# A change to a kernel

A Trainium2 kernel in raw Bass. Each change is traced through the code before it is run; then its result is given, and at the end why.

## The inputs

From the reference program:

~~~python
D_MODEL = 1024
BATCH = 1
SEQ = 128
DEPTH = 2
DEC_BATCH = 1
DEC_SEQ = 512
PAST_LEN = 256
GRID_W = 64
MIX_WIDTH = D_MODEL
ATT_WIDTH = MIX_WIDTH // 2
CONV_WIDTH = MIX_WIDTH - ATT_WIDTH
N_ATT_HEADS = 4
V_HEAD_DIM = ATT_WIDTH // N_ATT_HEADS
QK_HEAD_DIM = V_HEAD_DIM // 2
N_CONV_GROUPS = 8
CONV_K = 3
ROPE_BASE = 10000.0
D_FF = 2816
N_EXPERTS = 8
TOP_K = 2
D_FF_EXPERT = 1408
N_DENSE = (DEPTH + 1) // 2
N_MOE = DEPTH // 2
N_MOD = 6
Q_BLOCK = 128
NORM_EPS = 1e-6
IN_COLS = 3 * ATT_WIDTH + 3 * CONV_WIDTH
kernel_name = 'hybrid_diffattn_shortconv_prefix_dit_step'
_drawn_inputs = setup_inputs
def setup_inputs(seed: int = 0) -> dict:
    key = jax.random.key(seed)
    ks = jax.random.split(key, 21)
    f32 = jnp.float32
    def nrm(k, shape, s):
        return jax.random.normal(k, shape, f32) * s
    return {
        'x_prompt': nrm(ks[0], (BATCH, SEQ, D_MODEL), 1.0),
        'x_sample': nrm(ks[1], (DEC_BATCH, DEC_SEQ, D_MODEL), 1.0),
        'cache_k': nrm(ks[2], (DEC_BATCH, DEPTH, PAST_LEN, N_ATT_HEADS, 2, QK_HEAD_DIM), 1.0),
        'cache_v': nrm(ks[3], (DEC_BATCH, DEPTH, PAST_LEN, N_ATT_HEADS, V_HEAD_DIM), 1.0),
        'c': nrm(ks[4], (DEC_BATCH, D_MODEL), 1.0),
        'c_ctx': nrm(ks[5], (D_MODEL,), 1.0),
        'w_ada': nrm(ks[6], (DEPTH, D_MODEL, N_MOD * D_MODEL), 0.5 * D_MODEL ** -0.5),
        'b_ada': nrm(ks[7], (DEPTH, N_MOD * D_MODEL), 0.01),
        'norm_mix_g': 1.0 + nrm(ks[8], (DEPTH, D_MODEL), 0.02),
        'norm_ffn_g': 1.0 + nrm(ks[9], (DEPTH, D_MODEL), 0.02),
        'w_in': nrm(ks[10], (DEPTH, D_MODEL, IN_COLS), D_MODEL ** -0.5),
        'lambda_qk': nrm(ks[11], (DEPTH, 4, QK_HEAD_DIM), 0.1),
        'subln_g': 1.0 + nrm(ks[12], (DEPTH, V_HEAD_DIM), 0.02),
        'conv_w': nrm(ks[13], (DEPTH, CONV_K, CONV_WIDTH), CONV_K ** -0.5),
        'w_out': nrm(ks[14], (DEPTH, MIX_WIDTH, D_MODEL), MIX_WIDTH ** -0.5),
        'w_gu_dense': nrm(ks[15], (N_DENSE, D_MODEL, 2 * D_FF), D_MODEL ** -0.5),
        'w_down_dense': nrm(ks[16], (N_DENSE, D_FF, D_MODEL), D_FF ** -0.5),
        'w_router': nrm(ks[17], (N_MOE, D_MODEL, N_EXPERTS), D_MODEL ** -0.5),
        'w_gu_moe': nrm(ks[18], (N_MOE, N_EXPERTS, D_MODEL, 2 * D_FF_EXPERT), D_MODEL ** -0.5),
        'w_down_moe': nrm(ks[19], (N_MOE, N_EXPERTS, D_FF_EXPERT, D_MODEL), D_FF_EXPERT ** -0.5),
        'final_g': 1.0 + nrm(ks[20], (D_MODEL,), 0.02),
    }
def setup_inputs(seed=0):
    import zlib
    import numpy as np
    out = dict(_drawn_inputs(seed))
    spreads = {}
    factors = {'norm_mix_g': 2.804,
     'norm_ffn_g': 3.576,
     'subln_g': 24.885,
     'final_g': 8.812,
     'cache_k': 8.0,
     'cache_v': 8.0}
    for name, (base, spread) in spreads.items():
        noise = np.random.default_rng([zlib.crc32(name.encode()), seed]).standard_normal(out[name].shape)
        drawn = base * np.exp(spread * noise) if base else spread * noise
        out[name] = __import__('jax').numpy.asarray(drawn.astype(out[name].dtype))
    for name, factor in factors.items():
        out[name] = (out[name] * factor).astype(out[name].dtype)
    return out
~~~

## The kernel

This version passes the check below. Parts that the changes do not touch are left out, as marked.

~~~python
from contextlib import ExitStack
import concourse.bass as bass
from concourse import mybir
P = 128
D = 1024
KB = D // P
CTX, LAT, PAST = 128, 512, 256
T = CTX + LAT
HALF = T // 2
TA = T + 4
TT = T // P
NKEY = LAT + PAST
# ... lines 13 to 15 left out
HEADS, QK, VH = 4, 64, 128
CONV_BLOCKS = 4
# ... lines 18 to 40 left out
SEGMENTS = [(0, slice(0, CTX), slice(0, CTX), 0), (0, slice(CTX, HALF), slice(CTX, HALF), 1),
            (1, slice(0, HALF), slice(HALF, T), 1)]
TOKENS_OF = [(slice(0, CTX), 0), (slice(CTX, T), 1)]
# ... lines 44 to 116 left out
def mingle(items, groups, counts, allowed, quads={}):
    steps = [(g, k) for g in groups for k in range(KB)]
    at, done = {items.index(item): [row] for item, row in quads.items()}, 0
    for i, count in enumerate(counts):
# ... lines 121 to 129 left out
    for i, item in enumerate(items):
# ... lines 131 to 143 left out
for _c, (_kind, _j) in enumerate(IN_KINDS):
# ... lines 145 to 148 left out
IN_COUNTS = {"k": (0, 0, 0, 0), "q": (0, 0, 0, 0), "v": (0, 2, 1, 2), "gc": (1, 2, 1, 2), "xin": (1, 1, 1, 1),
             "gb": (1, 0, 0, 0), "turn": (0, 0, 0, 0)}
IN_SEQ[0] = mingle(IN_SEQ[0], range(3, 5), [IN_COUNTS[_kind][_j] for _kind, _j in IN_SEQ[0]], lambda i: True,
                   {("k", 1): ("ada", "rows", 2, 0), ("q", 1): ("ada", "rows", 2, 1), ("q", 2): ("ada", "turn", 2, 0)})
def numbered(seq):
    out, c = [], 0
    for item in seq:
        has = item[0] == "unit" and UNIT[item[2]][2] or item[0] not in ("turn", "unit", "ada")
        out.append((item, c if has else None))
        c += has
    return out, c
def blocks_of(seq):
    at, count, out = {}, 0, []
    for item in seq:
        key = item if item[0] == "ada" else (item[1], UNIT[item[2]][1])
        if key not in at:
            at[key] = count
            count += 1
        out.append(at[key])
    return out, count
IN_ITEMS = {l: numbered(IN_SEQ[l]) for l in range(LAYERS)}
DENSE_ITEMS = numbered(DENSE)
DENSE_BLOCKS = blocks_of(DENSE)
PAD, ROT = {}, {}
def plan():
    at, n, q, g = {}, 0, 0, 0
    for l in range(LAYERS):
        items, chunks = IN_ITEMS[l]
        steps = [("ada", 0, len(ADA_FIRST), 5)] if l == 0 else []
        steps += [("norm1", 0, l, l), ("in", chunks, len(items), len(items)),
                 ("sub", 0, HEADS, None), ("out", OUT_CH, OUT_CH, OUT_CH), ("norm2", 0, 1, 1)]
        if l % 2 == 0:
            steps += [("ffn", DENSE_ITEMS[1], len(DENSE), DENSE_BLOCKS[1])]
        else:
            steps += [("route", 0, 3 + TT, 3 + TT),
                      ("ffn", MAIN_N, MAIN_Q, MAIN_G)]
        for name, dn, dq, dg in steps:
            if dg is None:
                ROT[l], PAD[l] = g % 4, 1
                dg = 1
            at[l, name] = (n, q, g)
            n, q, g = n + dn, q + dq, g + dg
    return at
AT = plan()
NORM_AT = [(0, ADA_FIRST.index(("norm", 0, 0)), ADA_BLOCK["norm", 0]), AT[0, "norm2"], AT[1, "norm1"],
           AT[1, "norm2"]]
SPREAD_AT = [ADA_FIRST.index(("spread", 0, 0))]
ROWS_AT = [AT[0, "ada"][1] + ADA_FIRST.index(("rows", 0, 0))] + [
# ... lines 197 to 204 stand in the diff
def hybrid_step(nc, xT, condT, ada_w, in_w, out_w, gu_w, down_w, router_w, b_ada, g_mix, g_ffn, g_fin, lam_qk,
                subln, conv_w, kcT, vc, cos, sin, ident, iota, below, moe_down_w, y, newk, newv):
    with ExitStack() as ctx:
        def sb(name, shape, dt=F32, c=ctx):
            return c.enter_context(nc.sbuf_tensor(name, shape, dt))
        def sem(name):
            return ctx.enter_context(nc.semaphore(name))
        x = sb("x", [P, KB, T])
        with ExitStack() as ops:
            a_hi = sb("a_hi", [P, KB, TA], F32R, c=ops)
            a_lo = sb("a_lo", [P, KB, T], F32R, c=ops)
        yab = sb("yab", [P, 2, TT, D])
        yab_end = sb("yab_end", [P, KB * (TA - T)])
        ht = yab[:, 0]
        hraw = yab[:, 1].rearrange("p a b -> p (a b)").rearrange("p (k t) -> p k t", k=KB)
        raw = sb("raw", [P, RAW, CHUNK])
        w_hi = sb("w_hi", [P, SPLIT, CHUNK], F32R)
        w_lo = sb("w_lo", [P, SPLIT, CHUNK], F32R)
        with ExitStack() as cat_h:
            cc_hi = sb("cc_hi", [P, CONV_BLOCKS, T], F32R, c=cat_h)
        st = sb("st", [P, 2, T])
        tt = sb("tt", [P, 2, T])
        sq = sb("sq", [P, 2, T])
        ss = sb("ss", [P, T])
        diag = sb("diag", [P, TT, P])
        rms = sb("rms", [P, HEADS, TT])
        eps = sb("eps", [P, 1])
        cos_s = sb("cos_s", [P, LAT])
        sin_s = sb("sin_s", [P, LAT])
        ones = sb("ones", [P, P])
        idn = sb("idn", [P, P])
        cond = sb("cond", [P, KB, 2])
        cs = sb("cs", [P, KB, 32])
        fold = sb("fold", [P, 8])
        four_sum = sb("four_sum", [P, EXPERTS])
        pick = sb("pick", [P, 3])
        bada = sb("bada", [P, LAYERS, 6 * KB])
        mods = sb("mods", [P, LAYERS, 6 * KB, 2])
        gains = sb("gains", [P, LAYERS, 2, KB, 2])
        gmix = sb("gmix", [P, LAYERS, KB])
        gffn = sb("gffn", [P, LAYERS, KB])
        gfin = sb("gfin", [P, KB])
        tsum = sb("tsum", [P, TT])
        trms = sb("trms", [P, TT])
        tok_u = sb("tok_u", [P, TT], U32)
        no_slot = sb("no_slot", [P, EXPERTS * CAP // P], U32)
        slot_rows = sb("slot_rows", [P, ST, EXPERTS], U32)
        cond_f = sb("cond_f", [P, ST])
# ... lines 253 to 260 left out
        convw = sb("convw", [P, LAYERS, 3, CONV_BLOCKS])
        nbias = sb("nbias", [P, 4])
        rsum = sb("rsum", [P, HEADS, TT, 2])
        rinv = sb("rinv", [P, 2])
        cmix = sb("cmix", [P, 2])
        ssq = sb("ssq", [P, HEADS, TT])
        reps = sb("reps", [P, HEADS, TT])
# ... lines 268 to 294 left out
        with ExitStack() as mix:
            with ExitStack() as cat_a:
                ca_hi = sb("ca_hi", [P, HEADS, T], F32R, c=cat_a)
                ca_lo = sb("ca_lo", [P, HEADS, T], F32R, c=cat_a)
            kT = sb("kT", [P, HEADS, KCOLS], c=mix)
            qT = sb("qT", [P, HEADS, T], c=mix)
            vtok = sb("vtok", [P, KT, HEADS * VH], c=mix)
            with ExitStack() as vs:
                vT = sb("vT", [P, HEADS, T], c=vs)
            pr = sb("pr", [P, 2, 2, NKEY], c=mix)
            with ExitStack() as cat_c:
                cc_lo = sb("cc_lo", [P, CONV_BLOCKS, T], F32R, c=cat_c)
            gcx = sb("gcx", [P, CONV_BLOCKS, T], c=mix)
            pT = sb("pT", [P, 2, NKEY], c=mix)
            ada_raw = sb("ada_raw", [P, QUAD, D], c=mix)
        ada_acc = ada_raw[:, 2:4, :]
        att = ada_raw[:].rearrange("p a b -> p (a b)")[:, 0:HEADS * T].rearrange("p (h t) -> p h t", h=HEADS)
        lq = pr[:].rearrange("p a b c -> p (a b c)")[:, HEADS * T:].rearrange("p (l c) -> p l c", l=LAYERS)
# ... lines 313 to 333 left out
            before = sb("before", [P, TT + 1, EXPERTS], c=moe)
# ... lines 335 to 359 left out
        def cat_operand(k):
            return (ca_hi[:, k, :], ca_lo[:, k, :]) if k < HEADS else (cc_hi[:, k - HEADS, :], cc_lo[:, k - HEADS, :])
# ... lines 362 to 364 left out
        def turned_weights(l):
            return ps[:, (ROT[l] + 3) % 4].rearrange("p b c -> p (b c)")[:, 0:NKEY]
        def outputs(l):
            return ps[:, (ROT[l] + 3) % 4, 1, NKEY - 512:512].rearrange("p (a b) -> p a b", a=2)
# ... lines 369 to 407 left out
        ahi_done = sem("ahi_done")
# ... lines 409 to 413 left out
        conv_ready = sem("conv_ready")
# ... lines 415 to 428 left out
        att_ready = sem("att_ready")
# ... lines 430 to 505 left out
        operand = {}
        for l in range(LAYERS):
            for what, k in (("h1", KB), ("cat", KB), ("h2", KB), ("act", 2 * FB if l % 2 == 0 else 0)):
                if l % 2 and what == "h2":
                    k = 0
                operand[l, what] = count
                count += k
        @block.sync
        def _(sp):
# ... lines 515 to 540 left out
            for l in range(LAYERS):
                w = 0
                for item, c in IN_ITEMS[l][0]:
# ... lines 544 to 546 left out
                    if c == RAW:
# ... lines 548 to 550 left out
                        else:
                            sp.wait_ge(pv_done, l * NS)
# ... lines 553 to 561 left out
                sp.dma_start(newk[l], kT[:, :, 0:CTX]).then_inc(k_out, 16)
                sp.wait_ge(vt_ready, 4 * (l + 1))
                sp.dma_start(newv[l], vT[:, :, 0:CTX]).then_inc(v_out, 16)
# ... lines 565 to 573 left out
                if l % 2 == 0:
                    sp.wait_ge(alo_done, operand[l, "cat"] + KB)
# ... lines 576 to 580 left out
                else:
# ... lines 582 to 586 left out
                    def store_tokens(shared=()):
                        for t in range(TT):
                            for hf in range(2):
                                four, toks = slice(4 * hf, 4 * hf + 4), slice(t * P, (t + 1) * P)
                                if t in shared and hf == 1:
                                    sp.wait_ge(yblk_act, shared.index(t) + 1)
# ... lines 593 to 606 left out
                    sp.wait_ge(alo_done, operand[l, "cat"] + KB)
# ... lines 608 to 615 left out
                    for t in (0, 1, 3, 4, 2):
                        if t in ROWS_BY_POOL:
                            sp.wait_ge(ht_pool, ROWS_BY_POOL.index(t) + 1)
                        else:
                            sp.wait_ge(ht_dve, ROWS_BY_DVE.index(t) + 1)
# ... lines 621 to 649 left out
        def _(pe):
# ... lines 651 to 663 left out
            def project_out(l, opnd):
                n0, q0, g0 = AT[l, "out"]
                order = [4, 5, 6, 7, 0, 1, 2, 3]
                for c in range(2, OUT_CH):
                    pe.wait_ge(lo_done, n0 + c + 1)
                    open_block(g0 + c)
                    for j, k in enumerate(order):
# ... lines 671 to 749 left out
            for l in range(LAYERS):
                if l == 0:
                    n0, q0, g0 = AT[l, "ada"]
                    pe.wait_ge(cs_ready, 1)
                    for kind, grp, q in ADA_FIRST:
                        spread_done = (kind, grp, q) in ADA_FIRST[ADA_FIRST.index(("spread", 0, 0)) + 1:]
# ... lines 756 to 773 left out
                def scores(*ms):
                    todo = []
                    for m in ms:
                        if m >= 2 * NS:
                            continue
                        if m >= 3:
                            pe.wait_ge(exp_done, 2 * l * NS + m - 2)
                        nk = STEPS[m // 2][3]
                        todo += [(c0, m, min(nk, c0 + 512), min(nk, c0 + 512) == nk) for c0 in range(0, nk, 512)]
                    for c0, m, c1, last in sorted(todo):
                        h, t, k0, nk = STEPS[m // 2]
# ... lines 785 to 791 left out
                two_blocks([(n0, g0), (n0 + 1, g0 + 1)], operand[l, "h1"], 2 * l if l else None)
                for b, (item, c) in enumerate(IN_ITEMS[l][0]):
# ... lines 794 to 832 left out
                def weigh_values(i):
                    h, t, k0, nk = STEPS[i]
                    pe.wait_ge(pt_ready, l * NS + i + 1)
# ... lines 836 to 846 left out
                def first_chunks(cs_, j0, j1):
                    for j in range(j0, j1):
                        k = order[j]
                        pe.wait_ge(alo_done, operand[l, "cat"] + j + 1)
# ... lines 851 to 855 left out
                for i, (h, t, k0, nk) in enumerate(STEPS):
# ... lines 857 to 859 left out
                    if i == NS - 1:
                        pe.wait_ge(exp_done, 2 * (l + 1) * NS - 2)
                        pe.wait_ge(lo_done, on0 + 1)
                        first_chunks([0], 0, HEADS)
                    pe.wait_ge(comb_done, l * NS + i + 1)
                    if i > 0:
                        pe.wait_ge(pt_ready, l * NS + i)
                    if i > 1:
                        pe.wait_ge(att_ready, l * NS + i - 1)
# ... lines 869 to 875 left out
                pe.wait_ge(att_ready, l * NS + NS - 1)
                weigh_values(NS - 1)
                pe.wait_ge(exp_done, 2 * (l + 1) * NS)
                pe.wait_ge(lo_done, on0 + 2)
                first_chunks([1], 0, HEADS)
                for h in range(HEADS):
                    pe.wait_ge(att_norm, HEADS * l + h + 1)
                    if h >= 2:
                        pe.wait_ge(alo_done, operand[l, "cat"] + HEADS + h - 1)
# ... lines 885 to 888 left out
                    if h:
                        first_chunks([0, 1], HEADS + h - 1, HEADS + h)
                first_chunks([0, 1], KB - 1, KB)
                project_out(l, operand[l, "cat"])
                n0, q0, g0 = AT[l, "ffn"]
                if l % 2 == 0:
                    two_blocks([(n0, g0), (n0 + 1, g0 + 1)], operand[l, "h2"], 2 * l + 1)
                    for i, (item, c) in enumerate(DENSE_ITEMS[0]):
# ... lines 897 to 914 left out
                        for pos, k in pieces:
                            if down and b == 2 * FB:
                                pe.wait_ge(alo_done, operand[l, "act"] + half * FB + k + 1)
# ... lines 918 to 921 left out
                else:
# ... lines 923 to 1028 left out
                    def scatter_on(g, t, hf, hi_count):
                        for part, ready in ((ey_hi, ahi_done), (ey_lo, alo_done)):
# ... lines 1031 to 1037 left out
                    def turn_tokens(g, pooled=(), warm_up=0):
                        for t in range(TT):
# ... lines 1040 to 1042 left out
                            if t in pooled:
                                pe.wait_ge(pool_scaled, pooled.index(t) + 1)
# ... lines 1045 to 1055 left out
                    def main_expert(part):
                        oo = operand[l, "act"]
# ... lines 1058 to 1112 left out
                    def expert(u, it, now):
                        nn, qq, gg = mn + u * UNIT_CH, mq + u * len(EXPERT), mg + u * EXPERT_BLOCKS
                        oo = operand[l, "act"] + u * EXPERT_OPERANDS
# ... lines 1116 to 1157 left out
                    with pe.If(pe.value_load(most_i[0:1, 0:1], min_val=0, max_val=EXPERTS) < 1):
                        main_expert(MAIN[len(START):])
                        lg = g0 + MAIN_G
                        last_lo = operand[l, "act"] + LO_BASE[-1]
# ... lines 1162 to 1177 left out
                    with pe.Else():
# ... lines 1179 to 1181 left out
                        pe.wait_ge(alo_done, operand[l, "act"] + GENERAL * EXPERT_OPERANDS)
# ... lines 1183 to 1190 left out
        def _(act):
            def split_hi(n, q, it=0, pern=0, perq=0):
# ... lines 1193 to 1196 left out
                nc.scalar.activation(w_hi[:, s, :], raw[:, n % RAW, :], ACT.Copy).then_inc(hi_done, 1)
# ... lines 1198 to 1211 left out
            def keep_rstd():
                act.wait_ge(mm_done, SPREAD_AT[0] + 1)
                nc.scalar.activation(rstd, ps[:, NORM_AT[0][2] % 4, :, 0:HALF], ACT.Copy).then_inc(rstd_ready, 1)
# ... lines 1215 to 1219 left out
            def gained(i, kb):
                l, which = i // 2, i % 2
                if kb == 0:
                    act.wait_ge(mod_ready, i + 1)
                    nc.scalar.activation(a_hi[:, :, T:T + 2], mods[:, l, 3 * which * KB:(3 * which + 1) * KB, :], ACT.Copy)
                if i:
                    act.wait_ge(x_new, KB * (i - 1) + kb + 1)
                for toks, c in TOKENS_OF:
                    ins = nc.scalar.activation(a_hi[:, kb, toks], x[:, kb, toks], ACT.Copy,
                                               scale=gains[:, l, which, kb, c:c + 1])
                ins.then_inc(ahi_done, 1)
            def gained_raw(kb):
# ... lines 1232 to 1234 left out
                for toks, c in TOKENS_OF:
                    ins = nc.scalar.activation(hraw[:, kb, toks], x[:, kb, toks], ACT.Copy,
# ... lines 1237 to 1242 left out
            def take_rows(grp, g0):
                nc.scalar.activation(mrow, ps[:, (g0 + ADA_BLOCK["rows", grp]) % 4, 0, 0:QCOLS], ACT.Copy)\
# ... lines 1245 to 1248 left out
            for l in range(LAYERS):
                if l == 0:
# ... lines 1251 to 1255 left out
                    act.wait_ge(mm_done, ROWS_FIRST[1] + 1)
                    take_rows(0, g0)
                    keep_rstd()
                    act.wait_ge(mm_done, q0 + ADA_FIRST.index(("turn", 0, 0)) + 1)
                    act.wait_ge(mm_done, ROWS_FIRST[3] + 1)
                    take_rows(1, g0)
                    split_hi(0, 0)
                    split_hi(1, 0)
                    for kb in range(KB):
                        gained(0, kb)
                else:
                    keep_root(2 * l)
                n0, q0, g0 = AT[l, "in"]
                for b, (item, c) in enumerate(IN_ITEMS[l][0]):
                    kind, j = item[0], item[1]
                    if c is not None:
                        split_hi(n0 + c + 2, q0 + b)
                    if kind in ("k", "q", "v", "gc"):
                        buf = {"k": kT, "q": qT, "v": vT, "gc": gcx}[kind]
                        act.wait_ge(in_scaled, IN_CH * l + c + 1)
                        biased(buf[:, j, 0:T], ACT.Identity, c % 8, QK ** -0.5 if kind == "q" else 1.0)\
                            .then_inc({"k": kq_raw, "q": kq_raw, "v": vt_ready, "gc": gcx_ready}[kind], 1)
                if l == 0:
                    act.wait_ge(tok_set, 1)
                    nc.scalar.activation(tok[:, :, 0], tokf[:], ACT.Copy).then_inc(tok_hi, 1)
                act.wait_ge(lam_sum, LAYERS)
                nc.scalar.activation(lexp[:, l, :], lsum[:, l, :], ACT.Exp).then_inc(lam_exp, 1)
                act.wait_ge(v_out, 16 * (l + 1))
                act.wait_ge(mm_done, q0 + IN_SEQ[l].index(("turn", 3)) + 1)
                def exponentials(m):
                    i, s = m // 2, m % 2
                    nk = STEPS[i][3]
                    act.wait_ge(max_done, 2 * l * NS + m + 1)
                    if i >= 2:
                        act.wait_ge(tr_done, l * NS + i - 1)
                    nc.scalar.activation(pr[:, i % 2, s, 0:nk], score_rows(l, m)[:, 0:nk], ACT.Exp,
                                         bias=nbias[:, m % 4:m % 4 + 1],
                                         accum_out=rsum[:, STEPS[i][0], STEPS[i][1], s:s + 1])\
                        .then_inc(exp_done, 1)
                def take_tail(i):
                    nk = STEPS[i][3]
                    if i >= 2:
                        act.wait_ge(pv_done, l * NS + i - 1)
                    if nk > 512:
                        act.wait_ge(tr_tail, TAILS * l + tails(i))
                        nc.scalar.activation(pT[:, i % 2, 512:nk], turned_weights(l)[:, 512:nk], ACT.Copy).then_inc(pt_tail, 1)
                def take_transposed(i):
                    nk = STEPS[i][3]
                    act.wait_ge(tr_done, l * NS + i + 1)
# ... lines 1305 to 1311 stand in the diff
                for i in range(NS):
                    exponentials(2 * i)
                    if i >= 1:
                        take_tail(i - 1)
# ... lines 1316 to 1327 stand in the diff
                square_head(HEADS - 1)
                act.wait_ge(att_ms, l + 1)
                nc.scalar.activation(rms[:], ssq[:], ACT.Sqrt, scale=1.0 / VH).then_inc(att_root, 1)
                n0, q0, g0 = AT[l, "sub"]
                for h in range(HEADS):
                    act.wait_ge(mm_done, q0 + h + 1)
                    if h == 0:
                        act.wait_ge(k_out, 16 * (l + 1))
                    flat = ps[:, (ROT[l] + (3, 0)[h % 2]) % 4].rearrange("p b c -> p (b c)")
                    nc.scalar.activation(ca_hi[:, h, :], flat[:, 0:T], ACT.Copy, scale=subgs[:, l:l + 1])\
                        .then_inc(ahi_done, 1)
                n0, q0, g0 = AT[l, "out"]
                for c in range(OUT_CH):
                    if l == 0 or c < OUT_CH - 2:
                        split_hi(n0 + c + 2, q0 + c)
                    square(2 * l + 1, c)
                    if l == 0:
                        gained(1, c)
                    else:
                        gained_raw(c)
                if l == 0:
                    keep_root(1)
                else:
                    root(3, D)
                n0, q0, g0 = AT[l, "ffn"]
                if l % 2 == 0:
                    for i, (item, c) in enumerate(DENSE_ITEMS[0]):
                        if c is not None:
                            split_hi(n0 + c + 2, q0 + i)
                        if item[0] == "ada":
                            continue
                        u = item[1]
                        _, b, _, end, _ = UNIT[item[2]]
                        if not end:
                            continue
                        f, ff = b // 2, u * FB + b // 2
                        if b >= 2 * FB:
                            if u == 1 and b > 2 * FB:
                                square(2, b - 2 * FB - 1)
                                gained(2, b - 2 * FB - 1)
                        elif b % 2 == 0:
                            act.wait_ge(gate_scaled, ff + 1)
                            biased(st[:, f % 2, :], ACT.Silu, 2 * (ff % 4)).then_inc(silu_done, 1)
                        else:
                            act.wait_ge(t_done, ff + 1)
                            nc.scalar.activation(act_hi[:, f, :], tt[:, f % 2, :], ACT.Copy).then_inc(ahi_done, 1)
                else:
                    rn, rq, rg = AT[l, "route"]
                    act.wait_ge(mm_done, rq + 1)
                    nc.scalar.activation(lgT[:, T:T + 2], ps[:, rg % 4, 1, HALF:HALF + 2], ACT.Copy)
                    nc.scalar.activation(lgT[:, 0:T].rearrange("p (a b) -> p a b", a=2), ps[:, rg % 4, :, 0:HALF],
                                         ACT.Copy).then_inc(lgT_ready, 1)
                    act.wait_ge(rms_ready, 1)
                    for b, t in ((3, 1), (4, 2)):
                        act.wait_ge(mm_done, rq + b + 1)
                        nc.scalar.activation(ht[:, t, :].rearrange("p (a b) -> p a b", a=2), ps[:, (rg + b) % 4], ACT.Copy,
# ... lines 1384 to 1387 left out
                    nc.scalar.activation(grouped[:, :, :, 0], gates[:], ACT.Copy).then_inc(gates_hi, 1)
                    def slots_of(slot, u, i):
                        rows = slice(0, ROWS[i])
                        nc.scalar.activation(selT[rows, u, i, 0:512], ps[rows, slot, 0, :], ACT.Copy)
                        nc.scalar.activation(selT[rows, u, i, 512:T], ps[rows, slot, 1, 0:T - 512], ACT.Copy)
                        nc.scalar.activation(gsl[rows, u, i, :], ps[rows, slot, 1, 256:258], ACT.Copy)\
                            .then_inc(selT_ready, 1)
                    def gathered(slot, i, rows_, size):
                        nc.scalar.activation(
                            rows_[:, 4 * i:4 * i + 4, 0, :].rearrange("p (a k) c -> p a k c", a=2),
                            ps[:, slot, :, 0:2 * size].rearrange("p a (k c) -> p a k c", k=2), ACT.Copy)\
                            .then_inc(ahi_done, 1)
                    def last_outputs_hi():
                        for hf in range(2):
                            for st_ in range(ST):
                                rows, cols = slice(0, ROWS[st_]), slice(512 * hf, 512 * (hf + 1))
                                act.wait_ge(ey_scaled, ST * hf + st_ + 1)
                                nc.scalar.activation(ey_hi[rows, st_, cols], ey[rows, st_, cols], ACT.Copy)\
                                    .then_inc(ahi_done, 1)
                    def scale_rows(t, src):
                        act.wait_ge(rinv_ready, t + 1)
                        nc.scalar.activation(yab[:, 0, t, :].rearrange("p (a b) -> p a b", a=2), src, ACT.Copy,
                                             scale=trms[:, t:t + 1]).then_inc(rows_scaled, 1)
                    def token_roots(seeded=(), pooled=()):
# ... lines 1412 to 1415 left out
                        for t in range(TT):
                            if t >= 2 and t - 2 not in pooled:
                                scale_rows(t - 2, source(t - 2))
                            if t in seeded:
                                act.wait_ge(mm_done, q0 + MAIN_Q + LAST_ORDER.index((t, 1)) + 1)
# ... lines 1421 to 1430 left out
                    def outputs_hi(g, u):
                        for st_ in range(ST):
                            rows = slice(0, ROWS[st_])
                            nc.scalar.activation(ey_hi[rows, st_, :].rearrange("p (a b) -> p a b", a=2),
                                                 ps[rows, (g + st_) % 4], ACT.Copy,
                                                 scale=gslot[rows, u, st_:st_ + 1]).then_inc(ahi_done, 1)
                    def main_expert(part):
                        before_q = 0
                        for kind, e, i, q, g, c in part:
# ... lines 1440 to 1454 left out
                            elif kind == "comb":
# ... lines 1456 to 1458 left out
                                nc.scalar.activation(yab[:, 0, i, :], yab[:, 0, i, :], ACT.Copy, scale=g1[:, i:i + 1])\
                                    .then_inc(weighed, 1)
                            elif kind == "gu" and i % 2 == 0:
                                act.wait_ge(mm_done, q0 + q + 1)
                                act.wait_ge(t_done, FC0 + done - 2)
                                nc.scalar.activation(st[:, f % 2, 0:some], ps[:, slot, 0, some:2 * some], ACT.Copy)\
                                    .then_inc(gate_part, 1)
                            elif kind == "xt":
# ... lines 1467 to 1470 left out
                                nc.scalar.activation(x_tok[:, i, :].rearrange("p (a b) -> p a b", a=2), ps[:, slot],
                                                     ACT.Copy).then_inc(xt_done, 1)
                                if i == TT - 1 and part is MAIN:
                                    split_hi(n0, q0)
                            elif kind == "gu":
# ... lines 1476 to 1478 left out
                                if f:
                                    nc.scalar.activation(ea[:, f - 1, 0:some], tt[:, (f - 1) % 2, 0:some], ACT.Copy)\
                                        .then_inc(ahi_done, 1)
                                act.wait_ge(mm_done, q0 + q + 1)
                                nc.scalar.activation(tt[:, f % 2, CAP:CAP + some], ps[:, slot, 0, some:2 * some], ACT.Copy)\
                                    .then_inc(up_part, 1)
                                if f == FB - 1:
                                    act.wait_ge(t_done, FC0 + done)
                                    nc.scalar.activation(ea[:, f, 0:some], tt[:, f % 2, 0:some], ACT.Copy)\
                                        .then_inc(ahi_done, 1)
                                    if e == LAST_E:
                                        nc.scalar.activation(warm[:], eps[:], ACT.Sqrt)
                            elif kind == "down" and i == FB - 1:
                                if e < LAST_E:
# ... lines 1493 to 1495 left out
                                    nc.scalar.activation(ey[:, 0, :].rearrange("p (a b) -> p a b", a=2), ps[:, slot],
                                                         ACT.Copy).then_inc(ey_ready, 1)
                                else:
# ... lines 1499 to 1501 left out
                                    nc.scalar.activation(ey[0:some, 1, :].rearrange("p (a b) -> p a b", a=2),
                                                         ps[BASE:BASE + some, (g0 + g + 1) % 4], ACT.Copy)\
# ... lines 1504 to 1506 left out
                    def expert(u, it, now):
# ... lines 1508 to 1510 left out
                        for j, (kind, i, b, c) in enumerate(EXPERT):
# ... lines 1512 to 1520 left out
                            elif kind == "gu" and i % 2 == 0:
# ... lines 1522 to 1524 left out
                                nc.scalar.activation(st[:, f % 2, 0:CAP], ps[:, slot, 0, CAP:2 * CAP], ACT.Copy)\
                                    .then_inc(gate_part, 1)
                            elif kind == "gu":
# ... lines 1528 to 1531 left out
                                if f:
                                    nc.scalar.activation(ea[:, f - 1, 0:CAP], tt[:, (f - 1) % 2, 0:CAP], ACT.Copy)\
                                        .then_inc(ahi_done, 1)
                                act.wait_ge(mm_done, qq + j + 1 + perq * now)
                                nc.scalar.activation(tt[:, f % 2, CAP:2 * CAP], ps[:, slot, 0, CAP:2 * CAP], ACT.Copy)\
                                    .then_inc(up_part, 1)
                                if f == FB - 1:
                                    act.wait_ge(t_done, ff + f + 1 + 2 * FB * now)
                                    nc.scalar.activation(ea[:, f, 0:CAP], tt[:, f % 2, 0:CAP], ACT.Copy).then_inc(ahi_done, 1)
# ... lines 1541 to 1549 left out
                    with act.If(act.value_load(most_i[0:1, 0:1], min_val=0, max_val=EXPERTS) < 1):
                        main_expert(MAIN)
                        token_roots(SEEDED, POOLED)
                        for t in SHARED:
                            act.wait_ge(mm_done, q0 + MAIN_Q + 2 * TT + t + 1)
                            for kb in range(4, KB):
                                ins = nc.scalar.activation(x[:, kb, t * P:(t + 1) * P],
                                                           ps[:, (g0 + MAIN_G + TT + t) % 4, 1, (kb - 4) * P:(kb - 3) * P],
                                                           ACT.Copy, scale=gfin[:, kb:kb + 1])
                            ins.then_inc(yblk_act, 1)
                    with act.Else():
# ... lines 1561 to 1563 left out
                        for t in range(TT):
                            act.wait_ge(hst_in[t % 2], 16 * (t // 2 + 1))
                            nc.scalar.activation(ht_hi[:, t, :], hst[:, t % 2, :], ACT.Copy).then_inc(hst_hi, 1)
# ... lines 1567 to 1573 left out
        def _(pool):
# ... lines 1575 to 1650 left out
            def load_modulation(groups):
                for grp in groups:
                    for k in range(KB):
                        m = KB * (grp - 3) + k
                        if grp == groups[0] and k < 2:
                            if grp == 3:
                                pool.wait_ge(mm_done, ROWS_AT[2] + 1)
                            else:
                                pool.wait_ge(alo_done, operand[0, "cat"] + KB)
# ... lines 1660 to 1680 left out
            for i, t in enumerate(ROWS_BY_POOL):
# ... lines 1682 to 1692 left out
        def _(dve):
# ... lines 1694 to 1703 left out
            def lo_part(dst, full, hi, done):
                dve.wait_ge(ahi_done, done)
                nc.vector.tensor_tensor(dst, full, hi.bitcast(F32), ALU.subtract).then_inc(alo_done, 1)
# ... lines 1707 to 1719 left out
            def gained_lo(i, kb, opnd):
                l, which = i // 2, i % 2
                dve.wait_ge(ahi_done, opnd + kb + 1)
# ... lines 1723 to 1749 left out
            def residual(l, g, gate, d, x_sem=None):
                for n, (hf, cols, toks, c) in enumerate(SEGMENTS):
# ... lines 1752 to 1826 left out
            for l in range(LAYERS):
                if l == 0:
# ... lines 1829 to 1832 left out
                    modulation(l, 0, g0 + ADA_BLOCK["turn", 0], q0 + ADA_FIRST.index(("turn", 0, 0)))
                    dve.wait_ge(row_done, 2)
                    dve.sem_inc(blk_free, 1)
                    modulation(0, 1, AT[0, "ada"][2] + ADA_BLOCK["turn", 1],
                               AT[0, "ada"][1] + ADA_FIRST.index(("turn", 1, 0)), 1)
                    split_lo(0)
                    for kb in range(KB):
                        gained_lo(0, kb, operand[0, "h1"])
                        if kb == 0:
                            split_lo(1)
                else:
                    gained_lo(2, KB - 1, operand[l, "h1"])
                n0, q0, g0 = AT[l, "in"]
                lat = slice(CTX, T)
                swp, cv = tt[:, 1, 0:LAT], tt[:, 0, :]
                def row_max(m):
                    if m >= 2 * NS:
                        return
                    dve.wait_ge(scores_done if m % 2 else scores_even, l * NS + m // 2 + 1)
                    nc.vector.tensor_reduce(nbias[:, m % 4:m % 4 + 1], score_rows(l, m)[:, 0:STEPS[m // 2][3]], AX, ALU.max,
# ... lines 1853 to 1857 left out
                def combine(i):
                    h, t, k0, nk = STEPS[i]
                    b = i % 2
                    dve.wait_ge(exp_done, 2 * (l * NS + i + 1))
# ... lines 1862 to 1867 left out
                for b, (item, c) in enumerate(IN_ITEMS[l][0]):
# ... lines 1869 to 1905 left out
                    elif kind in ("v", "gc"):
                        if kind == "v" and j == 0 and l:
                            dve.wait_ge(tr_done, l * NS)
                        dve.wait_ge(mm_done, q0 + b + 1)
                        scaled((vT if kind == "v" else gcx)[:, j, :], slot, c % 8).then_inc(in_scaled, 1)
# ... lines 1911 to 1916 left out
                            token_numbers()
                    elif kind == "xin":
                        dve.wait_ge(mm_done, q0 + b + 1)
                        scaled(tt[:, 1, :], slot, c % 8).then_inc(in_scaled, 1)
                        dve.wait_ge(in_scaled, done)
                        dve.sem_inc(blk_free, 1)
                        dve.wait_ge(gcx_ready, 4 * l + j + 1)
                        link(with_bias(gcx[:, j, :], tt[:, 1, :], c % 8, gcx[:, j, :]))
                    else:
                        last = j == CONV_BLOCKS - 1
                        if last:
                            row_max(0)
                            row_max(1)
                        link(nc.vector.tensor_scalar(cv, gcx[:, j, :], convw[:, l, 1, j:j + 1], None, ALU.mult))
                        for lo, hi in ((0, CTX), (CTX, T)):
                            link(nc.vector.scalar_tensor_tensor(cv[:, lo + 1:hi], gcx[:, j, lo:hi - 1],
                                                                convw[:, l, 0, j:j + 1], cv[:, lo + 1:hi],
                                                                op0=ALU.mult, op1=ALU.add))
                            link(nc.vector.scalar_tensor_tensor(cv[:, lo:hi - 1], gcx[:, j, lo + 1:hi],
                                                                convw[:, l, 2, j:j + 1], cv[:, lo:hi - 1],
                                                                op0=ALU.mult, op1=ALU.add))
                        if last:
                            row_max(2)
                            lambda_of_layer()
                            combine(0)
                        dve.wait_ge(mm_done, q0 + b + 1)
                        scaled(tt[:, 1, :], slot, c % 8).then_inc(in_scaled, 1)
                        dve.wait_ge(in_scaled, done)
                        dve.sem_inc(blk_free, 1)
                        if last:
                            row_max(3)
                            row_max(4)
                        if last:
                            combine(1)
                            row_max(5)
                            row_max(6)
                        link(with_bias(gcx[:, j, :], tt[:, 1, :], c % 8, cv))
                        dve.sem_inc(conv_ready, 1)
                def take_output(i):
                    h, t, _, _ = STEPS[i]
                    dve.wait_ge(pv_done, l * NS + i + 1)
                    nc.vector.tensor_copy(att[:, h, t * P:(t + 1) * P], outputs(l)[:, i % 2, :]).then_inc(att_ready, 1)
                def sum_head(h):
                    dve.wait_ge(att_sq, HEADS * l + h + 1)
                    nc.vector.tensor_reduce(ssq[:, h, :], sq[:, h % 2, :].rearrange("p (t c) -> p t c", c=VH), AX, ALU.add)\
                        .then_inc(att_sum, 1)
                for i in range(NS):
                    if i >= 2:
                        combine(i)
# ... lines 1966 to 1976 stand in the diff
                take_output(NS - 1)
                sum_head(HEADS - 1)
                dve.wait_ge(att_sum, HEADS * (l + 1))
                nc.vector.tensor_tensor(ssq[:], ssq[:], reps[:], ALU.add).then_inc(att_ms, 1)
                sn, sq0, sg = AT[l, "sub"]
                dve.wait_ge(att_root, l + 1)
                link(nc.vector.reciprocal(rms[:], rms[:]))
                def scale_head(h):
                    each = att[:, h, :].rearrange("p (t c) -> p t c", c=VH)
                    nc.vector.tensor_tensor(each, each, rms[:, h, :].unsqueeze(2).broadcast_to([P, TT, VH]), ALU.mult)\
                        .then_inc(att_norm, 1)
                scale_head(0)
                for h in range(HEADS):
                    if h + 1 < HEADS:
                        scale_head(h + 1)
                    dve.wait_ge(ahi_done, operand[l, "cat"] + HEADS + h + 1)
                    flat = ps[:, (ROT[l] + (3, 0)[h % 2]) % 4].rearrange("p b c -> p (b c)")
                    nc.vector.scalar_tensor_tensor(ca_lo[:, h, :], flat[:, 0:T], subgs[:, l:l + 1],
                                                   ca_hi[:, h, :].bitcast(F32), op0=ALU.mult, op1=ALU.subtract)\
                        .then_inc(alo_done, 1)
                if PAD[l]:
                    dve.sem_inc(blk_free, PAD[l])
                n0, q0, g0 = AT[l, "out"]
                for c in range(OUT_CH):
                    if l == 0 or c < OUT_CH - 2:
                        split_lo(n0 + c + 2)
                    if l == 0 and c:
                        gained_lo(1, c - 1, operand[0, "h2"])
                    dve.wait_ge(mm_done, q0 + c + 1)
                    residual(l, g0 + c, 2, c, x_new)
                if l == 0:
                    gained_lo(1, KB - 1, operand[0, "h2"])
                else:
                    reciprocal_root(3)
                n0, q0, g0 = AT[l, "ffn"]
                if l % 2 == 0:
                    for i, (item, c) in enumerate(DENSE_ITEMS[0]):
                        if c is not None:
                            split_lo(n0 + c + 2)
                        g = g0 + DENSE_BLOCKS[0][i]
                        if item[0] == "ada":
                            modulation_item(item, g, q0 + i)
                            continue
                        weigh_modulation(item)
                        u = item[1]
                        opnd = operand[l, "act"] + u * FB
                        _, b, _, end, _ = UNIT[item[2]]
                        if not end:
                            continue
                        f, ff = b // 2, u * FB + b // 2
                        if b >= 2 * FB:
                            if u == 1 and b > 2 * FB:
                                gained_lo(2, b - 2 * FB - 1, operand[1, "h1"])
# ... lines 2030 to 2040 left out
                        else:
                            if f:
                                lo_part(act_lo[:, f - 1, :], tt[:, (f - 1) % 2, :], act_hi[:, f - 1, :], opnd + f)
# ... lines 2044 to 2050 left out
                            if f == FB - 1:
                                lo_part(act_lo[:, f, :], tt[:, f % 2, :], act_hi[:, f, :], opnd + FB)
                else:
                    rn, rq, rg = AT[l, "route"]
                    def scaled_rows(t):
                        dve.wait_ge(ht_scaled, ROWS_BY_POOL.index(t) + 1)
                        dve.sem_inc(blk_free, 1)
                    def shifted_rows(b, t):
# ... lines 2059 to 2064 left out
                        dve.wait_ge(ht_dve, ROWS_BY_DVE.index(t) + 1)
# ... lines 2066 to 2143 left out
                    def expert_lo(e, f, some, done):
                        full, hi = tt[:, f % 2, 0:some], ea[:, f, 0:some]
                        if e == 0:
                            lo_part(ea[:, f, CAP:CAP + some], full, hi, done)
                            return
                        dve.wait_ge(ahi_done, done)
# ... lines 2150 to 2158 left out
                    def last_conditions():
                        dve.wait_ge(slots_in, 16 * ST)
                        for st_ in range(ST):
                            rows = slice(0, ROWS[st_])
                            link(nc.vector.tensor_copy(cond_f[rows, st_:st_ + 1], slot_rows[rows, st_, LAST_E:EXPERTS]))
                            link(nc.vector.tensor_scalar(cond_f[rows, st_:st_ + 1], cond_f[rows, st_:st_ + 1],
                                                         float(CTX), None, ALU.is_ge))
# ... lines 2166 to 2168 left out
                    def gathered_lo(slot, i, done, rows_, size):
                        dve.wait_ge(ahi_done, done)
# ... lines 2171 to 2181 left out
                    def outputs_lo(g, u, done0):
                        for st_ in range(ST):
                            done = done0 + st_ + 1
                            dve.wait_ge(ahi_done, done)
# ... lines 2186 to 2195 left out
                    def last_outputs(g, done0):
                        dve.wait_ge(gate_of_in, 16 * ST)
                        dve.wait_ge(yg_out, 16 * ST * LAST_E)
                        for hf in range(2):
# ... lines 2200 to 2209 left out
                            for st_ in range(ST):
                                rows = slice(0, ROWS[st_])
                                dve.wait_ge(ahi_done, done0 + ST * hf + st_ + 1)
# ... lines 2213 to 2245 left out
                    def weights_of_experts():
# ... lines 2247 to 2250 left out
                        for o, share in enumerate((g1, g2)):
# ... lines 2252 to 2276 left out
                    def main_expert(part):
                        oo = operand[l, "act"]
# ... lines 2279 to 2370 left out
                    def expert(u, it, now):
                        nn, qq, gg = mn + u * UNIT_CH, mq + u * len(EXPERT), mg + u * EXPERT_BLOCKS
                        oo = operand[l, "act"] + u * EXPERT_OPERANDS
                        pern, perq, perg, pero = 2 * UNIT_CH, 2 * len(EXPERT), 2 * EXPERT_BLOCKS, 2 * EXPERT_OPERANDS
                        ff = FC0 + u * FB
                        for j, (kind, i, b, c) in enumerate(EXPERT):
# ... lines 2377 to 2398 left out
                            elif kind == "gu":
                                f = i // 2
                                if f:
                                    lo_part(ea_two[:, f - 1, 1, :], tt[:, (f - 1) % 2, 0:CAP], ea_two[:, f - 1, 0, :],
# ... lines 2403 to 2414 left out
                                if f == FB - 1:
                                    lo_part(ea_two[:, f, 1, :], tt[:, f % 2, 0:CAP], ea_two[:, f, 0, :],
# ... lines 2417 to 2431 left out
                    with dve.If(dve.value_load(most_i[0:1, 0:1], min_val=0, max_val=EXPERTS) < 1):
                        main_expert(MAIN_REST)
                        for t in range(2, TT):
# ... lines 2435 to 2439 left out
                            add_tokens(t, g0 + MAIN_G + t, q0 + MAIN_Q + LAST_ORDER.index((t, 1)) + 1)
# ... lines 2441 to 2476 left out
def kernel(**inputs):
# ... lines 2478 to 2487 left out
    I = {k: np.asarray(v) for k, v in inputs.items()}
# ... lines 2489 to 2519 left out
    kc = I["cache_k"][0].reshape(LAYERS, PAST, HEADS, P).transpose(0, 3, 2, 1)
    vc = I["cache_v"][0].reshape(LAYERS, PAST // P, P, HEADS * VH).transpose(0, 2, 1, 3)
# ... lines 2522 to 2534 left out
    outs = [("y", (P, KB, T)), ("newk", (LAYERS, P, HEADS, CTX)), ("newv", (LAYERS, P, HEADS, CTX))]
# ... lines 2536 to 2539 left out
    newk = np.asarray(r["newk"]).transpose(0, 3, 2, 1).reshape(1, LAYERS, CTX, HEADS, 2, QK)
    newv = np.asarray(r["newv"]).transpose(0, 3, 2, 1).reshape(1, LAYERS, CTX, HEADS, VH)
    return arr(y[:CTX])[None], arr(y[CTX:])[None], arr(newk), arr(newv)
~~~

## The check

Each version is built for the chip and then run in the instruction-level simulator with its race detector on. The run must end, and the outputs must be finite and agree with the reference within bounds. A version can fail by a data race, a semaphore race, a deadlock, NaN or inf, wrong values, a read of memory that it has not written, or a refusal by the build. The simulator fills memory that was never written with NaN and refuses most reads of bytes that still belong to an earlier tile. The race detector takes semaphore waits and drains, with what follows from them, as order. Queue order serves between TensorE's matmuls and transposes, except in the row-tile case below; on another engine it does not order a compute instruction's write after an earlier compute instruction's read, whatever the distance. It also counts as data races, when nothing orders them, two engines on one PSUM bank and 32-partition quadrant, reads included; two matmuls from different row tiles of one tiling mode into one bank and quadrant; and two Pool instructions in which different Q7 cores both read or both write the same 16 partitions, the cores being counted from each operand's start partition. A wait on an engine's compute instruction covers its earlier compute instructions. Most reads of SBUF or PSUM bytes last written under another tensor's name are refused, padding included.

## Change 1, to the kernel above

~~~diff
--- before.py
+++ after.py
@@ -197,8 +197,9 @@
     AT[_l, _stage][1] + _i for _l, _stage, _seq in ((0, "in", IN_SEQ[0]), (0, "ffn", DENSE))
     for _i, _item in enumerate(_seq) if _item[:2] == ("ada", "rows")]
 ROWS_FIRST = [AT[0, "ada"][1] + ADA_FIRST.index(("rows", _g, _q)) for _g in range(2) for _q in range(2)]
-STEPS = [(h, t, 0, CTX) if t == 0 else (h, t, CTX, NKEY) for h in range(HEADS) for t in range(TT)]
+STEPS = [(h, 0, 0, CTX) for h in range(HEADS)] + [(h, t, CTX, NKEY) for h in range(HEADS) for t in range(1, TT)]
 NS = len(STEPS)
+HEAD_END = [max(i for i, step in enumerate(STEPS) if step[0] == h) for h in range(HEADS)]
 def tails(i):
     return sum(nk > 512 for _, _, _, nk in STEPS[:i + 1])
 TAILS = tails(NS - 1)
@@ -1305,7 +1306,7 @@
                     nc.scalar.activation(pT[:, i % 2, 0:min(nk, 512)], turned_weights(l)[:, 0:min(nk, 512)], ACT.Copy)\
                         .then_inc(pt_ready, 1)
                 def square_head(h):
-                    act.wait_ge(att_ready, l * NS + (h + 1) * TT)
+                    act.wait_ge(att_ready, l * NS + HEAD_END[h] + 1)
                     if h >= 2:
                         act.wait_ge(att_sum, HEADS * l + h - 1)
                     nc.scalar.activation(sq[:, h % 2, :], att[:, h, :], ACT.Square).then_inc(att_sq, 1)
@@ -1316,12 +1317,11 @@
                     exponentials(2 * i + 1)
                     if i >= 1:
                         take_transposed(i - 1)
-                    if i % 5 == 0:
-                        j = i // 5
-                        act.wait_ge(conv_ready, 4 * l + j + 1)
-                        nc.scalar.activation(cc_hi[:, j, :], gcx[:, j, :], ACT.Copy).then_inc(ahi_done, 1)
-                    if i % 5 == 2 and i > 5:
-                        square_head(i // 5 - 1)
+                    if i < CONV_BLOCKS:
+                        act.wait_ge(conv_ready, 4 * l + (CONV_BLOCKS if i else 1))
+                        nc.scalar.activation(cc_hi[:, i, :], gcx[:, i, :], ACT.Copy).then_inc(ahi_done, 1)
+                    if i - 3 in HEAD_END:
+                        square_head(HEAD_END.index(i - 3))
                 nc.scalar.activation(warm[:], eps[:], ACT.Sqrt)
                 take_tail(NS - 1)
                 take_transposed(NS - 1)
@@ -1966,11 +1966,10 @@
                         take_output(i - 2)
                         row_max(2 * i + 3)
                         row_max(2 * i + 4)
-                    if i % 5 == 0:
-                        j = i // 5
-                        lo_part(cc_lo[:, j, :], gcx[:, j, :], cc_hi[:, j, :], operand[l, "cat"] + j + 1)
-                    if i % 5 == 3 and i > 5:
-                        sum_head(i // 5 - 1)
+                    if i < CONV_BLOCKS:
+                        lo_part(cc_lo[:, i, :], gcx[:, i, :], cc_hi[:, i, :], operand[l, "cat"] + i + 1)
+                    if i - 4 in HEAD_END:
+                        sum_head(HEAD_END.index(i - 4))
                 link(nc.vector.scalar_tensor_tensor(reps[:], rsum[:, :, :, 0], EPS * VH, rsum[:, :, :, 0],
                                                     op0=ALU.mult, op1=ALU.mult))
                 take_output(NS - 2)
~~~

### Trace

1. Hunks in diff order.
 - `STEPS`: the four prompt steps come first, then 16 latent steps by head. `HEAD_END` is new. `NS` stays 20. This touches every use of `STEPS[i]`, `tails(i)`, `score_rows`, `pr`, `pT`, `rsum` and `att`.
 - `square_head`: its `att_ready` wait becomes `l * NS + HEAD_END[h] + 1`.
 - ACT loop: `cc_hi` 0..3 are written in trips 0..3 instead of 0, 5, 10, 15, and the `conv_ready` wait becomes 1 then 4. `square_head` moves.
 - DVE loop: `cc_lo` 0..3 are written in trips 0..3. `sum_head` moves.

2. Constants. Steps 0..3 are (h, 0, 0, 128). Steps 4..7 are head 0 with t=1..4, steps 8..11 head 1, 12..15 head 2 and 16..19 head 3. `HEAD_END` = [7, 11, 15, 19]. Each (h, t) still occurs once, so `rsum[:, h, t, s]` and `att[:, h, t*P:(t+1)*P]` are fully written. `tails` is 0 through step 3, 1 at step 4 and 16 at step 19, so `TAILS` remains 16.

3. Does `square_head` see a whole head? `take_output` runs in step order, and `att_ready` at l*20+8 means steps 0..7 were copied. That includes head 0's t=0 (step 0) and t=1..4 (steps 4..7). Head 3 waits for 20 and its t=0 was step 3. Complete for all heads.

4. Can `square_head` block? ACT calls it for i-3 in `HEAD_END`: i=10, 14, 18, and head 3 comes after the loop. At i=10 ACT needs `take_output(7)`, in DVE trip 9. That trip needs `combine(9)`, hence exps 18 and 19 from ACT trip 9, and `pv_done` 8. ACT's own `exponentials(21)` in trip 10 already needed `row_max(21)`, which DVE issues after `take_output(7)`. No new cycle.
 `sum_head` runs at i=11, 15, 19 and needs the squares from ACT trips 10, 14, 18. `square_head(2)` at trip 18 needs `att_sum` 1 from DVE trip 11, and `square_head(3)` needs `sum_head(1)` from trip 15. The offsets from each head's last step, 3 and 4, equal the old ones (i=7 and 8 after step 4).

5. Does the wait for all four `conv_ready` at ACT trip 1 deadlock? DVE increments the fourth after `row_max(3)`, `row_max(4)`, `combine(1)`, `row_max(5)` and `row_max(6)`.
 `combine(1)` needs exps 0..3. ACT issues exps 2 and 3, `take_tail(0)` and `take_transposed(0)` before the new wait. `take_transposed(0)` needs PE trip 0, which waits `comb_done` 1; `combine(0)` has been issued by then.
 `row_max(6)` needs scores m=6, whose PE wait is `exp_done` 2*l*NS+4, met. If those scores sit in PE trip 1 behind `pt_ready` l*NS+1, ACT has already given that. They cannot sit in trip 2 behind `att_ready` 1, since the old DVE order would have hung there too. No circle.

6. DVE trips 0..3 now wait for ACT trips 0..3.
 - Trip 0: `cc_hi[0]` follows exps 0 and 1 and `conv_ready` 4l+1.
 - Trip 2: `combine(2)`, `take_output(0)`, `row_max(7)` and `row_max(8)` come before `lo_part` 2. ACT trip 2 needs maxima 4 and 5, available, and `tr_done` 2 from PE trip 1, which needs `comb_done` 2.
 - Trip 3: ACT needs `tr_done` 3, so PE trip 2 with `comb_done` 3, `pt_ready` 2 and `att_ready` 1, all produced earlier.
 The counts `operand[l, "cat"] + i + 1` rise in the same order as before, ahead of the heads' operands.

7. Overlays. `cat_h` closes before `st` and `tt` are made, and `cc_hi` is 4*T against 2*T + 2*T. So `cc_hi[:, 2]` lies on `tt[:, 0]` (`cv`) and `cc_hi[:, 3]` on `tt[:, 1]`, both still in use during the convolutions. Would an early write destroy them? `act.wait_ge(conv_ready, 4 * l + (CONV_BLOCKS if i else 1))` holds trips 1..3 until the last `with_bias(gcx[:, j, :], tt[:, 1, :], c % 8, cv)` has been linked. `cc_hi[:, 0]` on `st[:, 0]` keeps its old wait. Do later DVE steps use `st` or `tt`? The old writes at trips 5..15 left combines running to 19, so a scratch there would already have clashed; `combine`'s body is partly left out.

8. `cc_lo` likewise lies over `gcx`. `lo_part` for i writes in place after ACT read the same block (`ahi_done`), and all convolutions precede DVE trip 0. `gcx[:, i]` is not read again in the printed lines.

9. `pr` lies over `vT` plus `lq`, which starts at flat 2560, inside `pr[:, 1, 1, 256:]`. ACT waits `lam_sum`, `v_out` and the last turn before any exponential, and step 1 now writes only 128 columns. The overwrite therefore happens later than before. `att` lies over `ada_raw`: head 3's first block, floats 1920..2047, is now written at step 3. All PE "ada" items of the stage precede the attention steps on PE, and DVE's write waits `pv_done`.

10. PSUM bank 1 of the turned slot holds the tails and the outputs. Short after short is a new neighbourhood. PE trip i waits `pt_ready` l*NS+i and, for i>1, `att_ready` l*NS+i-1, so the previous output read is over before the next output write. The last one has its own `att_ready` wait. The Trainium skill's PSUM page states that two engines on one bank and quadrant collide, reads included; these waits separate PE from DVE. ACT's `take_tail` does nothing for nk=128, and `tr_tail` counts agree at step 4 (value 1). The handling of `pt_tail` on PE is left out.

11. Data for heads 1..3 is wanted earlier. Scores m>=3 wait for exps, which follow `row_max(0)`, late in DVE's projection stream. Of heads 1..3, only m=2, now head 1, lacks that wait; its guard stands in left-out lines 794 to 832, and the item order is left out too. `vtok` for heads 1..3 at steps 1..3 follows the turns that ACT waits for, but its copy wait is also left out. Latent keys and cached keys of heads 0..2 are wanted later than before, head 3's at the same steps.

12. Short scores use columns 0:128 of a slot, and the width comes from `STEPS[m // 2][3]` on PE, DVE and ACT alike, so nothing unwritten is read. No storage is added.

13. Weighing: no printed line yields a fault. The riskiest new access is the early `cc_hi` write over `st`/`tt`, closed by the `conv_ready` wait for four. The remaining doubt is a hidden guard tied to the old step order, such as for head 1 at m=2. The forecast is a pass.

Verdict before the run: it passes the check (chance of passing: 82 in 100).

### Result

The version passed the check. It also gave the right result on a Trainium2 chip.

## Why change 1 passed

A near version failed with a data race:

~~~text
RaceCondition: Single-core race (core 0)
WRITE(cc_hi) without proper synchronization with prior op READ(tt) which is DVE instruction #251, but this WRITE is only synchronized with DVE instructions through #249.
Prior Instruction I-22437 : DVE TensorScalarPtr out=[dt.float32@gcx_set+1920:[[2560, 128], [1, 128]]] in=[dt.float32@tt_set+640:[[1280, 128], [1, 128]], dt.float32@bcol_set+14:[[16, 128], [1, 1]], dt.float32@tt_set:[[1280, 128], [1, 128]]] op0=AluOpType.add reverse0=False op1=AluOpType.mult reverse1=False apply_transpose=False is_tensor_scalar_addr=False is_scalar_tensor_tensor=True is_tensor_tensor_scan=False negate_second_output=False 
[cut]
~~~

From that version to this one:

~~~diff
--- before.py
+++ after.py
@@ -1319,5 +1319,5 @@
                         take_transposed(i - 1)
                     if i < CONV_BLOCKS:
-                        act.wait_ge(conv_ready, 4 * l + i + 1)
+                        act.wait_ge(conv_ready, 4 * l + (CONV_BLOCKS if i else 1))
                         nc.scalar.activation(cc_hi[:, i, :], gcx[:, i, :], ACT.Copy).then_inc(ahi_done, 1)
                     if i - 3 in HEAD_END:
~~~

The riskiest spot is the early write of `cc_hi`. Its stack `cat_h` closes before `st` and `tt` are made, and 4*T floats equal 2*T + 2*T, so `cc_hi[:, 2, :]` falls on `tt[:, 0]`, the convolution scratch `cv`.

The last convolution ends with `with_bias(gcx[:, j, :], tt[:, 1, :], c % 8, cv)`, issued after `row_max(5)` and `row_max(6)`. In ACT trip 2, `exponentials(5)` waits on DVE's work only as far as `row_max(5)`, and the near version's `4 * l + i + 1` is 4l+3, the third convolution. Neither covers that read.

The message reports this: DVE #251 reads `tt_set` and `tt_set+640` and writes `gcx_set+1920`, block 3, with the `cc_hi` write ordered only through #249. The block written is cut off; likely it is block 2. Block 3 already waited for 4l+4.

`CONV_BLOCKS if i else 1` makes trip 2 wait for 4l+4, which DVE raises after the linked `with_bias`. Before change 1 block 2 was written in trip 10, where `exponentials(20)` waits on `row_max(20)` from DVE trip 8, behind every convolution. The deciding rule comes from the check and message: another engine's overwrite needs semaphore order after the read.

The trace in hindsight. Step 7 decided it: it mapped `cc_hi[:, 2]` onto `tt[:, 0]` and closed the hazard with the wait for four, which is what the near version's race confirms. No step that carried the verdict proved false. Step 10 says that `take_tail` does nothing for nk=128, but from step 2 on it still waits for `pv_done`; its `tr_tail` wait and its copy are skipped. Step 5 leaned in part on the old DVE order for where scores m=6 sit, since the calls to `scores` are left out. Step 7 on `combine`'s scratch, step 10 on `pt_tail` in PE and step 11 on the guard for head 1 at m=2 rested on left-out lines. The pass settles these doubts for the check; the chip run gave the right result but does not show each order separately.

To carry over. When writes move earlier into memory that overlays another tensor, find the last reader of those bytes and check that the wait covers it, since a per-block count may have been safe only through later waits in the old order.
